# A change to a kernel

A Trainium2 kernel in Tile. Each change is traced through the code before it is run; then its result is given, and at the end why.

## The inputs

From the reference program:

~~~python
D_MODEL = 1024
BATCH = 1
SEQ = 256
DEPTH = 2
DEC_BATCH = 8
DEC_SEQ = 1
PAST_LEN = 256
PAGE_SIZE = 128
HEAD_DIM = D_MODEL // 16
HEADS_PER_GROUP = 4
ATTN_GROUPS = ((128, 1), (512, 4), (2048, 16))
N_GROUPS = len(ATTN_GROUPS)
N_HEADS = N_GROUPS * HEADS_PER_GROUP
ATTN_WIDTH = N_HEADS * HEAD_DIM
POOL_WINDOWS = (2, 4, 8, 16)
POOL_WIDTH = D_MODEL // 4
POOL_GROUP_DIM = POOL_WIDTH // len(POOL_WINDOWS)
POOL_STATE = max(POOL_WINDOWS) - 1
D_FF = ((8 * D_MODEL // 3 + 127) // 128) * 128
N_MOD = 9
IN_WIDTH = 3 * ATTN_WIDTH + POOL_WIDTH + 2 * D_MODEL
EPS = 1e-6
kernel_name = "hybrid_dilated_pool_decoder_step"
_drawn_inputs = setup_inputs
def setup_inputs(seed: int = 0) -> dict:
    key = jax.random.key(seed)
    ks = jax.random.split(key, 32)
    f32 = jnp.float32
    def nrm(k, shape, s):
        return jax.random.normal(k, shape, f32) * s
    def cshape(w):
        return (DEPTH, DEC_BATCH, min(w, PAST_LEN), HEADS_PER_GROUP, HEAD_DIM)
    w0, w1, w2 = ATTN_GROUPS[0][0], ATTN_GROUPS[1][0], ATTN_GROUPS[2][0]
    return {
        'x_prompt': nrm(ks[0], (BATCH, SEQ, D_MODEL), 1.0),
        'x_sample': nrm(ks[1], (DEC_BATCH, DEC_SEQ, D_MODEL), 1.0),
        'cache_k_g0': nrm(ks[2], cshape(w0), 1.0),
        'cache_v_g0': nrm(ks[3], cshape(w0), 1.0),
        'cache_k_g1': nrm(ks[4], cshape(w1), 1.0),
        'cache_v_g1': nrm(ks[5], cshape(w1), 1.0),
        'cache_k_g2': nrm(ks[6], cshape(w2), 1.0),
        'cache_v_g2': nrm(ks[7], cshape(w2), 1.0),
        'state_pool': nrm(ks[8], (DEPTH, DEC_BATCH, POOL_STATE, POOL_WIDTH), 1.0),
        'c_prompt': nrm(ks[9], (BATCH, D_MODEL), 1.0),
        'c_sample': nrm(ks[10], (DEC_BATCH, D_MODEL), 1.0),
        'w_ada': nrm(ks[11], (DEPTH, D_MODEL, N_MOD * D_MODEL), 0.5 * D_MODEL ** -0.5),
        'b_ada': nrm(ks[12], (DEPTH, N_MOD * D_MODEL), 0.02),
        'norm_g': 1.0 + nrm(ks[13], (DEPTH, 3, D_MODEL), 0.02),
        'ffn_w1': nrm(ks[14], (DEPTH, 2, D_MODEL, 2 * D_FF), D_MODEL ** -0.5),
        'ffn_w2': nrm(ks[15], (DEPTH, 2, D_FF, D_MODEL), D_FF ** -0.5),
        'w_in': nrm(ks[16], (DEPTH, D_MODEL, IN_WIDTH), D_MODEL ** -0.5),
        'q_norm_g': 1.0 + nrm(ks[17], (DEPTH, HEAD_DIM), 0.02),
        'k_norm_g': 1.0 + nrm(ks[18], (DEPTH, HEAD_DIM), 0.02),
        'w_oa': nrm(ks[19], (DEPTH, ATTN_WIDTH, D_MODEL), ATTN_WIDTH ** -0.5),
        'pool_w': nrm(ks[20], (DEPTH, len(POOL_WINDOWS), POOL_GROUP_DIM, POOL_GROUP_DIM), POOL_GROUP_DIM ** -0.5),
        'pool_scale': 1.0 + nrm(ks[21], (DEPTH, POOL_WIDTH), 0.02),
        'w_op': nrm(ks[22], (DEPTH, POOL_WIDTH, D_MODEL), POOL_WIDTH ** -0.5),
        'w_out': nrm(ks[23], (DEPTH, D_MODEL, D_MODEL), D_MODEL ** -0.5),
    }
def setup_inputs(seed=0):
    import zlib
    import numpy as np
    out = dict(_drawn_inputs(seed))
    spreads = {}
    factors = {'norm_g': 2.829, 'q_norm_g': 48.531, 'k_norm_g': 8.665, 'pool_scale': 8.0}
    for name, (base, spread) in spreads.items():
        noise = np.random.default_rng([zlib.crc32(name.encode()), seed]).standard_normal(out[name].shape)
        drawn = base * np.exp(spread * noise) if base else spread * noise
        out[name] = __import__('jax').numpy.asarray(drawn.astype(out[name].dtype))
    for name, factor in factors.items():
        out[name] = (out[name] * factor).astype(out[name].dtype)
    return out
~~~

## The kernel

This version passes the check below. Parts that the changes do not touch are left out, as marked.

~~~python
import heapq
from contextlib import ExitStack
import concourse.bass as bass
import concourse.tile as tile
from concourse import mybir
from concourse._compat import with_exitstack
F32 = mybir.dt.float32
F32R = mybir.dt.float32r
I32 = mybir.dt.int32
AF = mybir.ActivationFunctionType
OP = mybir.AluOpType
AX = mybir.AxisListType
PSUM = bass.MemoryType.PSUM
P = 128
D = 1024
# ... lines 16 to 18 left out
NP = 256
NS = 8
NT = NP + NS
# ... lines 22 to 24 left out
PIECES = (([(0, 0, 13)], 0, 13), ([(0, 0, 13)], 13, 13), ([(0, 0, 6), (1, 6, 7)], 26, 13),
# ... lines 26 to 28 left out
          (61, 64, 67, 70, 73), (95, 97, 99, 101, 103, 106, 109, 112, 115, 118), ())
FIRST = ((0, 2), (2, 4), (4, 6), (6, 8))
FIRST_LOADS = (("a", 0), ("w", 0), ("a", 1), ("w", 1), ("a", 2), ("w", 2), ("a", 3), ("w", 3))
FIRST_ORDER = (("warm", 28), ("use", 0, 1), ("warm", 3), ("rms",), ("high", 0), ("high", 1), ("norm", 0), ("low", 0),
               ("low", 2), ("warm", 12), ("use", 1, 1), ("mm", 0, 0), ("low", 1), ("low", 3), ("use", 1, 0), ("high", 2),
               ("norm", 1), ("low", 4), ("high", 3), ("low", 6), ("warm", 8), ("mm", 1, 0), ("use", 2, 1), ("mm", 0, 1),
               ("mm", 1, 1), ("low", 5), ("low", 7), ("use", 2, 0), ("norm", 2), ("warm", 6), ("mm", 2, 0), ("mm", 2, 1),
               ("high", 4), ("low", 8), ("high", 5), ("low", 10), ("low", 9), ("low", 11), ("use", 3, 1), ("mm", 0, 2),
               ("mm", 1, 2), ("use", 3, 0), ("norm", 3), ("mm", 2, 2), ("warm", 3), ("mm", 3, 0), ("mm", 3, 1),
# ... lines 38 to 44 stand in the diff
C_G = C_FM + 2
C_PM = C_G + 16
C_BLK = C_PM + 2
C_NEG = C_BLK + 128
C_SB = C_NEG + 128
C_IW = C_SB + 55
C_LM = C_IW + 2
C_N = C_LM + 1
F_ID = 0
# ... lines 54 to 61 left out
class Clock:
# ... lines 63 to 66 left out
    def free(self, what):
        while self.free_at.get(what, 0.0) > self.t:
            yield min(self.free_at[what] - self.t, 0.3)
    def hold(self, what, eng=None):
        self.free_at[what] = eng.t + self.LATENCY if eng else 1e9
# ... lines 72 to 74 left out
    def run(self, until):
        while self.tasks and self.tasks[0][0] <= until:
            _, n, gen = heapq.heappop(self.tasks)
# ... lines 78 to 87 left out
class Engine:
    def __init__(self, eng, clock, fixed, each):
        self.eng, self.clock, self.fixed, self.each, self.t = eng, clock, fixed, each, 0.0
    def __getattr__(self, name):
        f = getattr(self.eng, name)
        def emit(*a, **k):
            n = 1
            for d in (a[1] if name == "tensor_reduce" else a[0]).shape[1:]:
# ... lines 96 to 101 left out
class Weights:
    RAW, HI, LO = 3, 4, 4
    def __init__(self, nc, act, vec, src, extra, raw_pool, hi_pool, lo_pool, on_tile):
        self.nc, self.A, self.V = nc, act, vec
        self.rp, self.hp, self.lp = raw_pool, hi_pool, lo_pool
        self.on_tile, self.bufs = on_tile, self.HI
        self.src, self.slot, self.tiles = [], [], src.shape[0]
        for t in range(src.shape[0]):
            self.src += extra.get(t, [])
            self.slot.append(len(self.src))
            self.src.append(src[t])
        self.n = len(self.src)
        self.raw, self.hi, self.lo = {}, {}, {}
        self.loaded = self.high = self.low = self.seen = 0
    def load_to(self, n):
        while self.loaded < min(n, self.n):
            t = self.rp.tile([P, 16 * 128], F32, name="wraw")
            self.nc.sync.dma_start(t, self.src[self.loaded])
# ... lines 120 to 123 left out
    def high_to(self, n):
        while self.high < min(n, 2 * self.tiles):
            i = self.high
            self.load_to(self.slot[i // 2] + 1)
            self.hi[i] = self.hp.tile([P, 1024], F32R, name="whi", bufs=self.bufs)
            self.A.copy(self.hi[i], self.half(i))
            self.high += 1
    def low_one(self, n):
        j, c = n // 2, n % 2 * 512
        if j not in self.lo:
            self.lo[j] = self.lp.tile([P, 1024], F32R, name="wlo", bufs=self.bufs)
        self.V.tensor_tensor(self.lo[j][:, c:c + 512], self.half(j)[:, c:c + 512],
                                     self.hi[j][:, c:c + 512].bitcast(F32), op=OP.subtract)
    def low_to(self, n):
        while self.low < min(n, 4 * self.tiles):
            i, c = self.low // 2, self.low % 2 * 512
            self.high_to(i + 1)
            if c == 0:
                self.lo[i] = self.lp.tile([P, 1024], F32R, name="wlo", bufs=self.bufs)
# ... lines 143 to 157 left out
def decoder_step_kernel(ctx: ExitStack, tc: tile.TileContext, wts, ada0, ada, xin, first_in, consts_in, sel_in,
# ... lines 159 to 161 left out
    pool = lambda name, bufs, **kw: ctx.enter_context(tc.tile_pool(name=name, bufs=bufs, **kw))
# ... lines 163 to 171 left out
    ps_ada = pool("ps_ada", 1, space=PSUM)
    ps_sc = pool("ps_sc", 2, space=PSUM)
    ps_tr = pool("ps_tr", 1, space=PSUM)
    ps_oo = pool("ps_oo", 1, space=PSUM)
    ctx.enter_context(tc.manual_schedule())
    clock = Clock()
    V = Engine(nc.vector, clock, 0.07, 1.04e-3)
    A = Engine(nc.scalar, clock, 0.15, 0.86e-3)
    G = Engine(nc.gpsimd, clock, 0.15, 2.2e-3)
# ... lines 181 to 185 left out
    cc = cst.tile([P, C_N], F32, name="cc")
    hs = cst.tile([P, 12, P], F32R, name="hs")
    ident = fc[:, F_ID:F_ID + 128]
    ones_d = cst.tile([P, P], F32, name="ones_d")
    G.memset(ones_d, 1.0 / D)
    sc_t = fc[:, F_C:F_C + KC * 32].rearrange("p (k t) -> p k t", t=32)
    A.activation(sc_t, sc_t, AF.Silu)
# ... lines 193 to 195 left out
    G.memset(acc[:, NT:288], 1.0)
    mods = [modp.tile([P, 9, KC, 9], F32, name="mods") for _ in range(DEPTH)]
    ada_order = [(l, k, q) for l in range(DEPTH) for k in range(9) for q in range(4)][8:]
    in_stream, in_fill = [], []
    for n, (s_, f_) in enumerate(ADA_RUNS):
        in_stream.append([ada_order.pop(0) for _ in range(s_)])
        in_fill += [ada_order.pop(0) for _ in range(f_)]
# ... lines 203 to 206 left out
    def ada_load(n, pool_, tag, bufs):
        for _ in range(n):
            if in_fill:
                a = in_fill.pop(0)
                t = pool_.tile([P, 2, 4, 256], F32, name="araw", tag=tag, bufs=bufs)
                nc.sync.dma_start(t, ada_src(*a).rearrange("p (k c n) -> p k c n", k=2, c=4))
                ada_raw.append((a, t))
    def ada_acc_tile(q, ps_pool, tag):
        if q == 0:
            ada_acc["pa"] = ps_pool.tile([P, 256], F32, name="pa", tag=tag)
        return ada_acc["pa"]
    def ada_use(n, ps_pool=None):
        done = []
        for _ in range(min(n, len(ada_raw))):
            (l, k, q), t = ada_raw.pop(0)
            if ps_pool:
                pa = ada_acc_tile(q, ps_pool, "pa")
            elif len(ada_raw) >= 3 - q:
                pa = ada_acc_tile(q, ps_sc, "sc")
            else:
                pa = ada_acc_tile(q, ps_ada, "pa")
# ... lines 228 to 257 left out
        for _ in ada_steps(*args):
# ... lines 259 to 276 left out
    for kv in range(2):
        copies.append((og0[kv], cg0[kv]))
        for src, dst in ((cg1, og1), (cg2, og2)):
# ... lines 280 to 284 left out
    def on_tile(t):
# ... lines 286 to 290 left out
        if t == 4:
            nc.sync.dma_start(cc, consts_in)
            w = W.raw[W.slot[t]]
            G.tensor_copy(sml.tile([P, 1], F32, name="tab"), w[:, 0:1])
# ... lines 295 to 304 left out
        V.tensor_scalar(t, v.bitcast(I32), 1, None, op0=OP.logical_shift_right)
# ... lines 306 to 310 left out
        V.tensor_tensor(a, a, v, op=OP.mult)
# ... lines 312 to 314 left out
        V.tensor_tensor(a, y, y, op=OP.mult)
        next(side, None)
        V.tensor_tensor(a, a, v, op=OP.mult)
# ... lines 318 to 320 left out
        V.scalar_tensor_tensor(y, a, 5.0, y, op0=OP.add, op1=OP.mult)
# ... lines 322 to 330 left out
    def rms(side=iter(())):
        ps = ps_oo.tile([P, 288], F32, name="oo")
        nc.tensor.matmul(ps, ones_d, acc, start=True, stop=True)
        vt = sml.tile([P, 9, 32], F32, name="vt", bufs=1)
# ... lines 335 to 337 left out
    def rms_rows(vt, side=iter(())):
# ... lines 339 to 354 left out
        V.tensor_tensor(h, hs, sh, op=OP.add)
        yield
        V.tensor_tensor(hs, hs, sh, op=OP.add)
        V.tensor_tensor(lw, hs, h.bitcast(F32), op=OP.subtract)
    def h_scale(l, i, m, rb, t):
        V.scalar_tensor_tensor(t, x[:, m, 0:NP], mods[l][:, 3 * i + 1, m, 0:1], rb[:, 0:NP],
                                       op0=OP.mult, op1=OP.mult)
    def h_shift(l, i, m, hi, t):
        A.activation(hi[:, m, 0:NP], t, AF.Identity, bias=mods[l][:, 3 * i, m, 0:1])
    def h_low(l, i, m, hi, lo, t):
        V.scalar_tensor_tensor(lo[:, m, 0:NP], t, mods[l][:, 3 * i, m, 0:1],
                                       hi[:, m, 0:NP].bitcast(F32), op0=OP.add, op1=OP.subtract)
    def new_h():
        return hp.tile([P, KC, NT], F32R, name="h_hi"), hp.tile([P, KC, NT], F32R, name="h_lo")
    def norm_mod(l, i, fill):
        fill.use(2)
        smp = h_samples(l, i, 0, KC)
        def before():
            if fill.done:
                yield from ada_steps(*fill.done.pop(0))
# ... lines 375 to 377 left out
        vt = rms(side)
        fill.use(5)
        ht = adap.tile([P, KC, NP], F32, name="ht", tag="araw", bufs=2)
        rb = rms_rows(vt, side)
# ... lines 382 to 395 left out
    def block(ps, b, ah, first, ahead=True):
        wh, wl = W.get(b, ahead)
        nc.tensor.matmul(ps, wh, ah, start=first, stop=False)
        nc.tensor.matmul(ps, wl, ah, start=False, stop=False)
        return wh
    def mm(ps, b, ops):
        n = len(ops)
        for k, (ah, al) in enumerate(ops):
            wh = block(ps, b + k, ah, k == 0)
            nc.tensor.matmul(ps, wh, al, start=False, stop=(k == n - 1))
            clock.tick(0.363)
        return b + n
    def mm_late(chunks, ops):
        n = len(ops)
        held = []
        for k, (ah, al) in enumerate(ops):
            for ps, b in chunks:
                held.append((k, ps, block(ps, b + k, ah, k == 0), al))
        for k, ps, wh, al in held:
            nc.tensor.matmul(ps, wh, al, start=False, stop=(k == n - 1))
        clock.tick(0.363 * n * len(chunks))
        return chunks[-1][1] + n
    def act_table(f):
        t = sml.tile([P, 1], F32, name="tab")
        A.activation(t, cst1, f)
    def acc_tile():
        return ps_mm.tile([P, NT], F32, name="mm")
    def residual(l, k, m, ps):
        g = mods[l][:, k, m]
        t = sml.tile([P, NS], F32, name="rs")
        V.scalar_tensor_tensor(x[:, m, 0:NP], ps[:, 0:NP], g[:, 0:1], x[:, m, 0:NP],
                                       op0=OP.mult, op1=OP.add)
        V.tensor_tensor(t, ps[:, NP:NT], g[:, 1:9], op=OP.mult)
        V.tensor_tensor(x[:, m, NP:NT], x[:, m, NP:NT], t, op=OP.add)
# ... lines 430 to 432 left out
    def ffn(l, i, b, h, nxt):
        hh, hl = h
        with tc.tile_pool(name="ffn", bufs=1) as fp:
# ... lines 436 to 444 left out
            def gated(c, pg, pu, s, a):
                A.activation(s, pg, AF.Silu)
                V.tensor_tensor(a, s, pu, op=OP.mult)
                yield min(V.done(), 2.7)
                A.copy(ah[:, c], a)
                yield min(A.done(), 2.7)
                V.tensor_tensor(al[:, c], a, ah[:, c].bitcast(F32), op=OP.subtract)
            for c in range(FC):
                if c < len(ready):
                    pg, pu = ready[c]
                else:
                    pg, pu = acc_tile(), acc_tile()
# ... lines 457 to 463 left out
                s = fp.tile([P, NT], F32, name="fsi", tag="ft", bufs=5)
                a = fp.tile([P, NT], F32, name="fa", tag="ft", bufs=5)
# ... lines 466 to 468 left out
            for m in range(KC):
                py = acc_tile()
# ... lines 471 to 477 left out
    def mixer(l, b, h):
        hh, hl = h
        mp = ctx.enter_context(ExitStack())
        mp_ = mp.enter_context(tc.tile_pool(name="mix", bufs=1))
        ax = ExitStack()
        at = ax.enter_context(tc.tile_pool(name="att", bufs=1))
# ... lines 484 to 490 left out
        rows = at.tile([P, 14, NT], F32, name="rows")
        qn = tg[:, 10:16]
        n16 = 16 + NP
        sqkv = at.tile([P, 9, 64], F32, name="sqkv")
        yq = at.tile([P, NT], F32, name="yq", tag="z")
        def kv_load(src, i):
            _, s0, n = PIECES[i]
            t = at.tile([P, n * 64], F32, name="kv", bufs=2)
            nc.sync.dma_start(t, src[l, :, s0 * 64:(s0 + n) * 64])
            return t
        def qk_chunk(j, ps, ss):
            dst = qn[:, j] if j < 6 else rows[:, j - 6]
            g = qg8[:, l:l + 1] if j < 6 else par[:, R_KG + l:R_KG + l + 1]
            sq = sml.tile([P, NT], F32, name="sq", bufs=4)
            A.activation(sq, ps, AF.Square)
            A.activation(dst, ps, AF.Copy, scale=g)
            st["sq"].append(sq)
            if j % 4 < 3:
                return
            yield A.done()
            i = j // 4
            for c in range(4):
                nc.tensor.matmul(ss[32 * c:32 * c + 32], cc[:, C_BO + 4 - 2 * i:C_BO + 36 - 2 * i], st["sq"].pop(0),
                                 start=(i == 0), stop=(i == 2), tile_position=(0, 32 * c))
# ... lines 515 to 517 left out
        def qk_norm(ss):
            v = at.tile([P, NT], F32, name="vq", tag="s", bufs=4)
            V.tensor_scalar(v, ss, EPS, None, op0=OP.add)
            t = at.tile([P, NT], I32, name="tq", tag="s", bufs=4)
            rsqrt(v, yq, t, t.bitcast(F32))
            yh, ys = [at.tile([P, NT], F32R, name="yr", tag="s", bufs=4) for _ in range(2)]
            V.tensor_copy(yh, yq)
            V.scalar_tensor_tensor(ys, yh.bitcast(F32), cc[:, C_LM:C_LM + 1], yq, op0=OP.mult, op1=OP.add)
            yield V.done()
            for j0 in range(0, 12, 2):
                yield from clock.free("sc")
                pb = [ps_sc.tile([P, NT], F32, name="sc") for _ in range(2)]
                for e in range(2):
                    nc.tensor.matmul(pb[e], hs[:, j0 + e], ys, start=True, stop=True)
                clock.t += 0.25
                for e in range(2):
                    j = j0 + e
                    dst = qn[:, j] if j < 6 else rows[:, j - 6]
                    V.tensor_tensor(dst, dst, pb[e], op=OP.mult)
                clock.hold("sc", V)
# ... lines 538 to 552 stand in the diff
                z = at.tile([P, 3, 4, 2, NS, 2], F32, name="z", tag="z")
                for e in range(2):
                    fm = cc[:, C_FM + e:C_FM + e + 1]
                    for q in range(2):
                        V.tensor_scalar(z[:, :, :, q, :, e],
                                                src[:, c0 + q:c0 + 6:2, NP:NT].unsqueeze(2).to_broadcast([P, 3, 4, NS]),
                                                fm, None, op0=OP.mult)
                yield V.done()
                yield from clock.free("tr")
                pz = ps_tr.tile([P, 3, 64], F32, name="tr")
                for i in range(3):
                    nc.tensor.matmul(pz[:, i], z[:, i].rearrange("p s a b c -> p (s a b c)"),
                                     cc[:, C_I2:C_I2 + 64], start=True, stop=True)
                clock.t += 0.65
                V.tensor_copy(sqkv[:, t:t + 3], pz)
                clock.hold("tr", V)
            s55 = at.tile([P, 55], F32, name="s55")
            for i, (gs, s0, n) in enumerate(PIECES):
                yield from kv_wait()
                kk = kv.pop(0)[0].rearrange("p (s d) -> p s d", d=64)
                for g, a0, n_ in gs:
                    V.tensor_tensor(kk[:, a0:a0 + n_], kk[:, a0:a0 + n_],
                                            sqkv[:, g].unsqueeze(1).to_broadcast([P, n_, 64]), op=OP.mult)
                yield V.done()
                V.tensor_reduce(s55[:, s0:s0 + n], kk, axis=AX.X, op=OP.add)
                clock.spawn(kv_next(), V.done())
            sp = at.tile([P, 3, 64], F32, name="sp")
            V.tensor_tensor(sp, sqkv[:, 3:6], sqkv[:, 0:3], op=OP.mult)
            V.tensor_reduce(s55[:, 52:55], sp, axis=AX.X, op=OP.add)
            V.tensor_tensor(s55, s55, cc[:, C_SB:C_SB + 55], op=OP.add)
            m1 = at.tile([P, 1], F32, name="m1")
            V.tensor_reduce(m1, s55, axis=AX.X, op=OP.max)
            yield V.done()
            yield from clock.free("tr")
            pt = ps_tr.tile([P, P], F32, name="tr")
            nc.tensor.transpose(pt, m1.to_broadcast([P, P]), ident)
            mb = at.tile([P, P], F32, name="mb")
            V.tensor_tensor(mb, pt, cc[:, C_NEG:C_NEG + 128], op=OP.add)
            nm = at.tile([P, 1], F32, name="nm")
            V.tensor_reduce(nm, mb, axis=AX.X, op=OP.max, negate=True)
            clock.hold("tr", V)
            yield V.done()
            p55 = at.tile([P, 55], F32, name="p55")
            l1 = at.tile([P, 1], F32, name="l1")
            A.activation(p55, s55, AF.Exp, bias=nm, accum_out=l1)
            yield A.done()
            yield from clock.free("tr")
            pt = ps_tr.tile([P, 1], F32, name="tr")
            nc.tensor.matmul(pt, cc[:, C_BLK:C_BLK + 128], l1, start=True, stop=True)
            rl = at.tile([P, 1], F32, name="rl")
            V.reciprocal(rl, pt)
            clock.hold("tr", V)
            V.tensor_scalar(p55, p55, rl, None, op0=OP.mult)
            os = at.tile([P, 3, 64], F32, name="os", tag="sp")
            o2 = at.tile([P, 64], F32, name="o2")
            for g in range(3):
                V.tensor_scalar(os[:, g], sqkv[:, 6 + g], p55[:, 52 + g:53 + g], None, op0=OP.mult)
            yield V.done()
            for i, (gs, s0, n) in enumerate(PIECES):
                yield from kv_wait()
                vv = kv.pop(0)[0].rearrange("p (d s) -> p d s", s=n)
                for g, a0, n_ in gs:
                    w = vv[:, :, a0:a0 + n_]
                    V.tensor_tensor(w, w, p55[:, s0 + a0:s0 + a0 + n_].unsqueeze(1).to_broadcast([P, 64, n_]),
                                            op=OP.mult)
                yield V.done()
                for g, a0, n_ in gs:
                    V.tensor_reduce(o2, vv[:, :, a0:a0 + n_], axis=AX.X, op=OP.add)
                    V.tensor_tensor(os[:, g], os[:, g], o2, op=OP.add)
                clock.spawn(kv_next(), V.done())
            zo = at.tile([P, 3, 2, 64], F32, name="zo", tag="z")
            for e in range(2):
                V.tensor_scalar(zo[:, :, e], os, cc[:, C_PM + e:C_PM + e + 1], None, op0=OP.mult)
            yield V.done()
            yield from clock.free("tr")
            po = ps_tr.tile([P, 6, NS], F32, name="tr")
            for g in range(3):
                nc.tensor.matmul(po[:, 2 * g:2 * g + 2].rearrange("p a b -> p (a b)"),
                                 zo[:, g].rearrange("p a b -> p (a b)"),
                                 cc[:, C_G:C_G + 16], start=True, stop=True)
            A.copy(oh[:, :, NP:NT], po)
            clock.hold("tr")
            yield A.done()
            V.tensor_tensor(ol[:, :, NP:NT], po, oh[:, :, NP:NT].bitcast(F32), op=OP.subtract)
            clock.hold("tr", V)
        def prompt(t, hp_):
            nk = t + 1
# ... lines 640 to 705 stand in the diff
            A.copy(dh, of[:, 0:3])
            yield A.done()
            V.tensor_tensor(ol[:, hp_:6:2, q0:q0 + 128], of[:, 0:3], dh.bitcast(F32), op=OP.subtract)
        def pooling():
            sm = at.tile([P, 2, NS], F32, name="sm")
            sa = at.tile([P, 2, 16 + NT], F32, name="sa")
            sb = at.tile([P, 2, 16 + NP], F32, name="sb")
            n = n16
            u = rows[:, 12:14]
            us = u[:, :, NP:NT]
            G.memset(sa[:, :, 0:16], 0.0)
            G.memset(sb[:, :, 0:16], 0.0)
            A.copy(sa[:, :, 16:17], u[:, :, 0:1])
            V.tensor_tensor(sa[:, :, 17:n], u[:, :, 1:NP], u[:, :, 0:NP - 1], op=OP.add)
            yield V.done()
            V.tensor_tensor(sb[:, :, 16:n], sa[:, :, 16:n], sa[:, :, 14:n - 2], op=OP.add)
            yield V.done()
            V.tensor_tensor(sa[:, 1, 16:n], sb[:, 1, 16:n], sb[:, 1, 12:n - 4], op=OP.add)
            V.tensor_tensor(sb[64:, 1, 16:n], sa[64:, 1, 16:n], sa[64:, 1, 8:n - 8], op=OP.add)
            yield V.done()
            for c in range(2):
                for r, src in ((0, sa), (64, sb)):
                    cnt = cc[r:r + 64, C_CNT + c * 16:C_CNT + c * 16 + 16]
                    V.tensor_tensor(src[r:r + 64, c, 16:32], src[r:r + 64, c, 16:32], cnt, op=OP.mult)
                    V.scalar_tensor_tensor(sa[r:r + 64, c, 16:n], src[r:r + 64, c, 16:n],
                                           cc[r:r + 64, C_IW + c:C_IW + c + 1], u[r:r + 64, c, 0:NP],
                                           op0=OP.mult, op1=OP.subtract)
                yield V.done()
            for i, w in enumerate((2, 4, 8, 16)):
                r = 64 * (i % 2)
                V.tensor_reduce(sm[r:r + 64, i // 2], st["state"][r:r + 64, i // 2, :, 16 - w:15],
                                        axis=AX.X, op=OP.add)
            V.tensor_tensor(sm, sm, us, op=OP.add)
            V.tensor_tensor(sm, sm, cc[:, C_IW:C_IW + 2].unsqueeze(2).to_broadcast([P, 2, NS]), op=OP.mult)
            V.tensor_tensor(sa[:, :, n:n + NS], sm, us, op=OP.subtract)
            yield V.done()
# ... lines 742 to 748 stand in the diff
            for c in range(2):
                A.activation(ph[:, c], pp[c], AF.Copy, scale=psc[c])
            yield A.done()
            for c in range(2):
                V.scalar_tensor_tensor(pl[:, c], pp[c], psc[c], ph[:, c].bitcast(F32),
                                               op0=OP.mult, op1=OP.subtract)
            clock.hold("sc", V)
            st["pool"] = True
        def start():
            if st.get("qk") and st.get("v"):
# ... lines 759 to 761 left out
                    clock.spawn(prompt(i // 2, i % 2))
        st = {"scored": 0, "ended": 0, "sq": []}
        kv = []
        def kv_next():
            n = st["kvn"]
            st["kvn"] += 1
            if n < 2 * len(PIECES):
                kv.append((kv_load(ksamp if n < len(PIECES) else vsamp, n % len(PIECES)), clock.t + 6.0))
            yield
# ... lines 771 to 776 stand in the diff
        st["pw"] = at.tile([P, 2, P], F32, name="pw")
        nc.gpsimd.dma_start(st["pw"], poolw_in[l])
        ss = ps_oo.tile([P, NT], F32, name="oo")
        two = [acc_tile(), acc_tile()]
        b = mm_late([(two[0], b), (two[1], b + KC)], hops)
        for j in range(36):
            if j < 2:
                ps = two[j]
            else:
                ps = acc_tile()
                b = mm(ps, b, hops)
            if j in (3, 5):
                clock.spawn(kv_next())
            if j == 26:
                while not st.get("qk"):
                    clock.tick(0.2)
                nc.sync.dma_start(rows_out[l], rows)
            if j == 13:
                act_table(AF.Exp)
            if j < 12:
# ... lines 797 to 803 stand in the diff
                if j == 19:
                    clock.spawn(pooling(), 0.5)
            else:
                while j == 30 and st["scored"] < 4:
                    clock.tick(0.2)
                A.activation(tg[:, j - 20], ps, AF.Tanh, scale=0.5)
        while not st.get("pool"):
            clock.tick(0.2)
        for m in range(KC):
            pp = acc_tile()
            b = mm(pp, b, [(ph[:, k], pl[:, k]) for k in range(2)])
            V.scalar_tensor_tensor(tg[:, 8 + m], tg[:, 8 + m], 1.0, pp, op0=OP.add, op1=OP.mult)
        clock.drain()
        ax.close()
        with tc.tile_pool(name="out", bufs=1) as op_:
            fill.pool = op_
            mh, ml = new_h()
            def merged(m):
                V.tensor_tensor(tg[:, m], tg[:, m], tg[:, 8 + m], op=OP.add)
                yield V.done()
                A.copy(mh[:, m], tg[:, m])
                yield A.done()
                V.tensor_tensor(ml[:, m], tg[:, m], mh[:, m].bitcast(F32), op=OP.subtract)
            for m in range(KC):
                pa = acc_tile()
                b = mm(pa, b, [(oh[:, k], ol[:, k]) for k in range(6)])
                V.scalar_tensor_tensor(tg[:, m], tg[:, m], 1.0, pa, op0=OP.add, op1=OP.mult)
# ... lines 831 to 835 left out
            py = [acc_tile(), acc_tile()]
            b = mm_late([(py[0], b), (py[1], b + KC)], mops)
            for m in range(KC):
                if m > 1:
                    py.append(acc_tile())
# ... lines 841 to 847 left out
    early = [(acc_tile(), acc_tile())]
    if ne > 1:
        early.append((acc_tile(), ps_tr.tile([P, NT], F32, name="tr")))
    if ne > 2:
        early.append(tuple(ps_sc.tile([P, NT], F32, name="sc") for _ in range(2)))
    with tc.tile_pool(name="start", bufs=1) as sp:
        first = {}
        def first_load(j):
            m0, m1 = FIRST[j]
            for k in (1, 0):
                n = KC * 128 * (m1 - m0)
                t = sp.tile([P, n], F32, name="a0", tag=f"a{n}",
                            bufs=2 * sum(m1 - m0 == b - a for a, b in FIRST))
# ... lines 861 to 863 left out
        def first_use(j, k):
            m0, m1 = FIRST[j]
            pa = ps_ada.tile([P, 32 * (m1 - m0)], F32, name="pa")
            t = first.pop((j, k))
            for r in range(KC):
                for c in range(4):
                    nc.tensor.matmul(pa[32 * c:32 * c + 32], sc_t[:, r], t[:, r, c],
                                     start=(r == 0), stop=(r == KC - 1), tile_position=(0, 32 * c))
            return ada_steps(0, k, m0, m1, pa)
        def first_norm(j):
# ... lines 874 to 878 left out
            ts = [sp.tile([P, NP], F32, name="ht", bufs=4) for m in range(m0, m1)]
# ... lines 880 to 885 left out
        def first_products(j, *tiles):
            for t in tiles:
                for e in range(2):
                    for k in range(*FIRST[j]):
                        ps = early[t][e]
                        wh = block(ps, 16 * t + KC * e + k, hi[:, k], k == 0, False)
                        nc.tensor.matmul(ps, wh, lo[:, k], start=False, stop=(k == KC - 1))
        def first_part(step, i, half):
            pools = W.hp, W.lp
            if half // 2 == 2:
                W.hp, W.lp, W.bufs = sp, sp, 2
            step(i)
            W.hp, W.lp, W.bufs = *pools, W.HI
# ... lines 899 to 903 left out
        def warm(n):
            pw = ps_oo.tile([P, 512], F32, name="oo")
            for _ in range(n):
                nc.tensor.matmul(pw, wr[:, 0:P], wr, start=True, stop=True)
        def first_rms():
            vt = rms()
            steps = first_use(0, 0)
            def side():
# ... lines 912 to 914 left out
                yield from steps
            rows_ = rms_rows(vt, side())
            for _ in steps:
# ... lines 918 to 925 left out
        for m in range(KC):
            for _ in sumsq(m):
                pass
        wr = sp.tile([P, 512], F32R, name="wr")
        G.memset(wr.bitcast(F32), 1.0)
        V.tensor_scalar(par[:, R_G:R_PS], par[:, R_G:R_PS], 0.375, None, op0=OP.mult)
        V.tensor_scalar(qg8, par[:, R_QG:R_QG + DEPTH], 0.125, None, op0=OP.mult)
        for op, *a in FIRST_ORDER:
            if op == "use":
                for _ in first_use(*a):
                    pass
            elif op == "rms":
                rb = first_rms()
            else:
                {"warm": warm, "norm": first_norm, "high": first_high, "low": first_low, "mm": first_products}[op](*a)
    clock.t = max(clock.t, V.t - 3.0)
    b, h = early, (hi, lo)
    for l in range(DEPTH):
        b, h = ffn(l, 0, b, h, (l, 1))
        b, h = mixer(l, b, h)
        b, h = ffn(l, 2, b, h, (l + 1, 0) if l + 1 < DEPTH else None)
# ... lines 947 to 962 stand in the diff
    for j in range(12):
        for e in range(2):
            sel[(p // 32 == j % 4) & (p % 16 == 2 * (j // 4) + e), j, e * 64:e * 64 + 64] = 1
    for k in range(2):
        for half in range(2):
            w = 2 ** (2 * k + half + 1)
            cnt = np.minimum(w, np.arange(16) + 1)
            o = C_CNT + k * 16
            c[64 * half:64 * half + 64, o:o + 16] = (np.float32(w) / cnt.astype(np.float32))[None]
            c[64 * half:64 * half + 64, C_IW + k] = 1.0 / w
    c[p, C_I2 + p % 64] = 1
    c[p, C_FM + p // 64] = 1
    r = p % 32
    c[p, C_G + (r // 16) * 8 + (r % 16) // 2] = 1
    c[p, C_PM + p % 2] = 1
    same = (p[:, None] % 32) == (p[None, :] % 32)
# ... lines 979 to 985 stand in the diff
        c[:, C_SB + s0:C_SB + s0 + n] = -sl[4 * g + hh][:, None] * (rows - row)
        c[:, C_SB + 52 + g] = np.where(seg == 0, 0, -big)
    return c, sel
def _first(call):
    import numpy as np
    f = np.zeros((P, F_N), np.float32)
    f[:, F_ID:F_ID + 128] = np.eye(P)
    ct = np.zeros((P, KC, 32), np.float32)
    ct[:, :, :9] = call.T.reshape(KC, P, 9).transpose(1, 0, 2)
    f[:, F_C:] = ct.reshape(P, -1)
    return f
def _sample_rows(caches, l):
    import numpy as np
    out = []
    for g, (s0, n) in enumerate(SEGS):
        a = caches[g][l][:, ::(1, 4, 16)[g]]
        a = a.reshape(NS, 4, n, 2, 2, 64).transpose(1, 3, 0, 4, 2, 5)
        out.append(a.reshape(P, n, 64))
    return np.concatenate(out, axis=1)
def kernel(**inputs):
    import numpy as np
    import concourse.bacc as _bacc
    import concourse.tile as _tile
    from concourse import mybir as _mybir
    from concourse.bass_utils import run_bass_kernel_spmd as _run
    a = {k: np.asarray(v) for k, v in inputs.items()}
    def blocks(w, order):
        k, m = w.shape
        t = w.reshape(k // P, P, m // P, P)
        return t.transpose(*order)
    def tiles(w):
        w = w.reshape(-1, 16, P, P)
        return w.transpose(0, 2, 1, 3).reshape(-1, P, 2048)
    stream = []
    for l in range(DEPTH):
        for f in range(2):
            w1 = a["ffn_w1"][l, f].reshape(KC, P, 2, FC, P).transpose(3, 2, 0, 1, 4)
            w2 = blocks(a["ffn_w2"][l, f], (2, 0, 1, 3))
            if f == 1:
                stream.append(tiles(blocks(a["w_in"][l], (2, 0, 1, 3))))
                stream.append(tiles(blocks(a["w_op"][l], (2, 0, 1, 3))))
                stream.append(tiles(blocks(a["w_oa"][l], (2, 0, 1, 3))))
                stream.append(tiles(blocks(a["w_out"][l], (2, 0, 1, 3))))
            stream.append(tiles(w1))
            stream.append(tiles(w2))
    wts = np.concatenate(stream, axis=0)
    wa = a["w_ada"].reshape(DEPTH, KC, P, 9, 8, 4, 32)
    ada = wa.reshape(DEPTH, 4, 2, P, 9, 8, 4, 32).transpose(0, 4, 1, 3, 2, 6, 5, 7).reshape(DEPTH * 36, P, 2048)
# ... lines 1034 to 1040 stand in the diff
    par[:, R_G:R_QG] = a["norm_g"].reshape(DEPTH * 24, P).T
    par[:, R_QG:R_KG] = np.tile(a["q_norm_g"], (1, 2)).T
    par[:, R_KG:R_PS] = np.tile(a["k_norm_g"], (1, 2)).T
    par[:, R_PS:] = a["pool_scale"].reshape(DEPTH * 2, P).T
    poolw = np.zeros((DEPTH, P, 2, P), np.float32)
    for l in range(DEPTH):
        for g in range(4):
            r = 64 * (g % 2)
            poolw[l, r:r + 64, g // 2, r:r + 64] = a["pool_w"][l, g]
    call = np.concatenate([a["c_prompt"], a["c_sample"]], axis=0)
    ck = [a[f"cache_k_g{g}"] for g in range(3)]
    cv = [a[f"cache_v_g{g}"] for g in range(3)]
    ksamp = np.stack([_sample_rows(ck, l).reshape(P, -1) for l in range(DEPTH)])
    vsamp = np.stack([np.concatenate([_sample_rows(cv, l)[:, s0:s0 + n].transpose(0, 2, 1).reshape(P, -1)
                                      for _, s0, n in PIECES], axis=1) for l in range(DEPTH)])
    state = a["state_pool"].transpose(0, 3, 1, 2).reshape(DEPTH, 2, P, NS, 15).transpose(0, 2, 1, 3, 4)
    lb = DEPTH * NS
    moved = {
        "cg0": np.stack([c[0][:, :, 1:].reshape(lb, 4, 8128) for c in (ck, cv)]),
        "cg1": np.stack([c[1].reshape(lb, 8, 8192) for c in (ck, cv)]),
        "cg2": np.stack([c[2].reshape(lb, 8, 8192) for c in (ck, cv)]),
        "cpool": a["state_pool"][:, :, 1:].reshape(lb, 14 * 256),
# ... lines 1063 to 1066 left out
    outs = {"y": (P, KC, NT), "rows": (DEPTH, P, 14, NT),
            "og0": moved["cg0"].shape, "og1": moved["cg1"].shape, "og2": moved["cg2"].shape,
            "opool": moved["cpool"].shape}
    nc = _bacc.Bacc("TRN2", target_bir_lowering=False, num_devices=1, dynamic_dma_scratch_size=8192)
    f32 = _mybir.dt.float32
    arrays, args = {}, []
    for name, v in ins.items():
        v = np.ascontiguousarray(v)
        arrays[f"in_{name}_dram"] = v
        args.append(nc.dram_tensor(f"in_{name}_dram", v.shape, f32, kind="ExternalInput").ap())
    for name, shape in outs.items():
        args.append(nc.dram_tensor(f"out_{name}_dram", shape, f32, kind="ExternalOutput").ap())
    with _tile.TileContext(nc) as tc:
# ... lines 1080 to 1090 stand in the diff
        for i in range(2):
            prompt.append(kv[i][:, None, NP - keep:NP, g])
            new = kv[i][:, NP:, g][:, :, None]
            old = got[f"og{g}"][i].reshape(DEPTH, NS, (127, 256, 256)[g], 4, 64)
            sample.append(np.concatenate([old, new], axis=2))
    pool_p = u[:, None, NP - 15:NP]
    pool_s = np.concatenate([got["opool"].reshape(DEPTH, NS, 14, 256), u[:, NP:][:, :, None]], axis=2)
    out = [y_p, y_s, *prompt, pool_p, *sample, pool_s]
    return tuple(np.ascontiguousarray(o) for o in out)
~~~

## The check

Each version is built for the chip and then run in the instruction-level simulator with its race detector on. The run must end, and the outputs must be finite and agree with the reference within bounds. A version can fail by a data race, a semaphore race, a deadlock, NaN or inf, wrong values, a read of memory that it has not written, or a refusal by the build. The simulator fills memory that was never written with NaN and refuses most reads of bytes that still belong to an earlier tile. Tile gives a tile its slot at its first write; tiles of one tag take their slots in the order in which the code first writes them, while other ready work may be reordered; a deadlock over slots is found when the kernel is built. The race detector takes semaphore waits and drains, with what follows from them, as order. Queue order serves between TensorE's matmuls and transposes, except in the row-tile case below; on another engine it does not order a compute instruction's write after an earlier compute instruction's read, whatever the distance. It also counts as data races, when nothing orders them, two engines on one PSUM bank and 32-partition quadrant, reads included; two matmuls from different row tiles of one tiling mode into one bank and quadrant; and two Pool instructions in which different Q7 cores both read or both write the same 16 partitions, the cores being counted from each operand's start partition. A wait on an engine's compute instruction covers its earlier compute instructions. Most reads of SBUF or PSUM bytes last written under another tensor's name are refused, padding included.

## Change 1, to the kernel above

~~~diff
--- before.py
+++ after.py
@@ -38,7 +38,7 @@
                ("mm", 3, 2), ("high", 6), ("low", 12), ("low", 13), ("high", 7), ("low", 14), ("low", 15))
 SLOPES = [2.0 ** (-8.0 * h / 12) for h in range(1, 13)]
 C_DIST = 0
-C_BO = C_DIST + 3 * 256
+C_BO = C_DIST + 256 + 384
 C_CNT = C_BO + 36
 C_I2 = C_CNT + 2 * 16
 C_FM = C_I2 + 64
@@ -538,15 +538,16 @@
             st["qk"] = True
             start()
         def v_rows():
-            vt = st["vt"] = at.tile([P, 2, 768], F32, name="vt")
-            for c in range(0, 6, 2):
+            va = st["va"] = at.tile([P, 2, 256], F32, name="va")
+            vb = st["vb"] = at.tile([P, 4, 2, 128], F32, name="vb")
+            for c in range(3):
                 yield from clock.free("tr")
-                pt = ps_tr.tile([P, 2, 2, 128], F32, name="tr")
-                for t in range(2):
-                    for e in range(2):
-                        nc.tensor.transpose(pt[:, t, e], rows[:, 6 + c + e, t * 128:t * 128 + 128], ident)
+                pt = ps_tr.tile([P, 4, 128], F32, name="tr")
+                for i in range(4):
+                    src = rows[:, 6 + i % 2, i // 2 * 128:i // 2 * 128 + 128] if c == 0 else st["vg"][:, c - 1, i].rearrange("p g k -> p (g k)")
+                    nc.tensor.transpose(pt[:, i], src, ident)
                 clock.t += 0.65
-                A.copy(vt[:, :, c * 128:c * 128 + 256].rearrange("p t (e d) -> p t e d", e=2), pt)
+                A.copy(va.rearrange("p t (h d) -> p (t h) d", h=2) if c == 0 else vb[:, :, c - 1], pt)
                 clock.hold("tr", A)
         def sample():
             for src, c0, t in ((qn, 0, 0), (rows, 0, 3), (rows, 6, 6)):
@@ -640,66 +641,76 @@
             u = 2 * t + hp_
             while st["scored"] < u or st["ended"] < u - 1:
                 yield 0.4
-            q0 = t * 128
-            s = [at.tile([P, 3, nk * 128], F32, name="s", bufs=4) for _ in range(2)]
-            for gs in ((0, 1, 2),) if t == 0 else ((0, 1), (2,)):
-                yield from clock.free("sc")
-                sc = [ps_sc.tile([P, len(gs), nk * 128], F32, name="sc") for _ in range(2)]
-                for i, g in enumerate(gs):
-                    c = 2 * g + hp_
+            q0, w0 = t * 128, nk * 128
+            w = w0 + 128
+            s = at.tile([P, 2, w], F32, name="s", tag="sw", bufs=2)
+            by4 = rows[:, 0:6, 0:NP].rearrange("p c (t a j) -> p c a t j", t=2, a=4)
+            yield from clock.free("sc")
+            sc = [ps_sc.tile([P, w], F32, name="sc") for _ in range(2)]
+            for e in range(2):
+                r = 64 * e
+                nc.tensor.matmul(sc[e][:, 0:w0], qn[r:r + 64, hp_, q0:q0 + 128], rows[r:r + 64, hp_, 0:w0],
+                                 start=True, stop=True, tile_position=(r, 0))
+            for g in (1, 2):
+                for a in range(4):
                     for e in range(2):
-                        r = 64 * e
-                        nc.tensor.matmul(sc[e][:, i], qn[r:r + 64, c, q0:q0 + 128], rows[r:r + 64, c, 0:nk * 128],
-                                         start=True, stop=True, tile_position=(r, 0))
-                clock.t += 0.22 * nk * len(gs) + 0.25
-                for i, g in enumerate(gs):
-                    d0 = C_DIST + g * 256 + (0 if t else 128)
-                    for e in range(2):
-                        V.scalar_tensor_tensor(s[e][:, g], cc[:, d0:d0 + nk * 128], -SLOPES[4 * g + 2 * hp_ + e],
-                                                       sc[e][:, i], op0=OP.mult, op1=OP.add)
-                clock.hold("sc", V)
+                        r, m = 64 * e, 32 * a
+                        nc.tensor.matmul(sc[e][m:m + 32, w0 + 64 * g - 64:w0 + 64 * g],
+                                         qn[r:r + 64, 2 * g + hp_, q0 + m:q0 + m + 32], by4[r:r + 64, 2 * g + hp_, a],
+                                         start=True, stop=True, tile_position=(r, m))
+            clock.t += 0.22 * nk + 0.55
+            d0 = C_DIST + 256 * t
+            for e in range(2):
+                V.scalar_tensor_tensor(s[:, e], cc[:, d0:d0 + w], -SLOPES[2 * hp_ + e], sc[e],
+                                               op0=OP.mult, op1=OP.add)
+            clock.hold("sc", V)
             st["scored"] += 1
             nm = at.tile([P, 2], F32, name="pnm", bufs=2)
             l1 = at.tile([P, 2], F32, name="pl1", bufs=2)
             rl = at.tile([P, 2], F32, name="prl", bufs=2)
-            for e in range(2):
-                V.tensor_reduce(nm[:, e:e + 1], s[e], axis=AX.XY, op=OP.max, negate=True)
+            V.tensor_reduce(nm, s, axis=AX.X, op=OP.max, negate=True)
             yield V.done()
             for e in range(2):
-                A.activation(s[e], s[e], AF.Exp, bias=nm[:, e:e + 1], accum_out=l1[:, e:e + 1])
+                A.activation(s[:, e], s[:, e], AF.Exp, bias=nm[:, e:e + 1], accum_out=l1[:, e:e + 1])
             yield A.done()
             V.reciprocal(rl, l1)
             for e in range(2):
-                sf = s[e].rearrange("p g k -> p (g k)")
-                for q in range(nk):
-                    yield from clock.free("tr")
-                    pt = ps_tr.tile([P, 3, 128], F32, name="tr")
-                    for i in range(3):
-                        k0 = (3 * q + i) * 128
-                        nc.tensor.transpose(pt[:, i], sf[:, k0:k0 + 128], ident)
-                    clock.t += 0.45
-                    A.copy(sf[:, 384 * q:384 * q + 384], pt.rearrange("p a b -> p (a b)"))
-                    clock.hold("tr", A)
+                yield from clock.free("tr")
+                pt = ps_tr.tile([P, nk + 1, 128], F32, name="tr")
+                for i in range(nk + 1):
+                    nc.tensor.transpose(pt[:, i], s[:, e, i * 128:i * 128 + 128], ident)
+                clock.t += 0.11 * nk + 0.25
+                A.copy(s[:, e], pt.rearrange("p a b -> p (a b)"))
+                clock.hold("tr", A)
             yield A.done()
             yield from clock.free("oo")
-            po = ps_oo.tile([P, 4, 128], F32, name="oo")
-            for g in range(3):
-                for kt in range(nk):
+            po = ps_oo.tile([P, 3, 128], F32, name="oo")
+            pb = acc_tile()[:, 0:128]
+            for a in range(4):
+                for g, out in ((0, po[:, 1]), (1, pb)):
                     for e in range(2):
-                        h_ = 4 * g + 2 * hp_ + e
-                        nc.tensor.matmul(po[64 * e:64 * e + 64, g], st["vt"][:, kt, h_ * 64:h_ * 64 + 64],
-                                         s[e][:, g, kt * 128:kt * 128 + 128], start=(kt == 0), stop=(kt == nk - 1),
-                                         tile_position=(0, 64 * e))
+                        r, d = 64 * g, 64 * e
+                        nc.tensor.matmul(out[d:d + 64, 32 * a:32 * a + 32], st["vb"][r:r + 64, a, hp_, d:d + 64],
+                                         s[r:r + 64, e, w0 + 32 * a:w0 + 32 * a + 32],
+                                         start=True, stop=True, tile_position=(r, d))
             for e in range(2):
-                nc.tensor.matmul(po[64 * e:64 * e + 64, 3], rl[:, e:e + 1].to_broadcast([P, 64]), ident,
+                nc.tensor.matmul(po[64 * e:64 * e + 64, 2], rl[:, e:e + 1].to_broadcast([P, 64]), ident,
                                  start=True, stop=True, tile_position=(0, 64 * e))
-            clock.t += 0.66 * nk + 0.45
+            for kt in range(nk):
+                for e in range(2):
+                    d = 64 * e
+                    nc.tensor.matmul(po[d:d + 64, 0], st["va"][:, kt, hp_ * 128 + d:hp_ * 128 + d + 64],
+                                     s[:, e, kt * 128:kt * 128 + 128], start=(kt == 0), stop=(kt == nk - 1),
+                                     tile_position=(0, d))
+            clock.t += 0.22 * nk + 0.8
             st["ended"] += 1
             of = at.tile([P, 4, 128], F32, name="of", bufs=2)
-            A.copy(of[:, 3], po[:, 3])
+            A.copy(of[:, 3], po[:, 2])
             clock.hold("oo")
             yield A.done()
-            V.tensor_tensor(of[:, 0:3], po[:, 0:3], of[:, 3].unsqueeze(1).to_broadcast([P, 3, 128]), op=OP.mult)
+            by = of[:, 3].unsqueeze(1)
+            V.tensor_tensor(of[:, 0:2], po[:, 0:2], by.to_broadcast([P, 2, 128]), op=OP.mult)
+            V.tensor_tensor(of[:, 2], pb, of[:, 3], op=OP.mult)
             clock.hold("oo", V)
             yield V.done()
             dh = oh[:, hp_:6:2, q0:q0 + 128]
@@ -742,7 +753,11 @@
             yield from clock.free("sc")
             pp = [ps_sc.tile([P, NT], F32, name="sc") for _ in range(2)]
             for c in range(2):
-                nc.tensor.matmul(pp[c], st["pw"][:, c], sa[:, c, 16:], start=True, stop=True)
+                for t in range(2):
+                    by4 = sa[:, c, 16 + 128 * t:144 + 128 * t].rearrange("p (j a) -> p a j", a=4)
+                    nc.tensor.matmul(pp[c][:, 128 * t:128 * t + 128].rearrange("p (a j) -> p a j", a=4),
+                                     st["pw"][:, c], by4, start=True, stop=True)
+                nc.tensor.matmul(pp[c][:, NP:NT], st["pw"][:, c], sa[:, c, n:n + NS], start=True, stop=True)
             clock.t += 0.9
             clock.hold("sc")
             psc = [par[:, R_PS + l * 2 + c:R_PS + l * 2 + c + 1] for c in range(2)]
@@ -771,6 +786,7 @@
         def kv_wait():
             while not kv or kv[0][1] > clock.t:
                 yield 0.3
+        st["vg"] = at.tile([P, 2, 4, 2, 64], F32, name="vg")
         st["kvn"] = 0
         st["state"] = at.tile([P, 2, NS, 15], F32, name="state")
         nc.gpsimd.dma_start(st["state"], state[l])
@@ -797,7 +813,15 @@
                 clock.spawn(qk_chunk(j, ps, ss))
                 clock.run(clock.t)
             elif j < 20:
-                A.copy(rows[:, j - 6], ps)
+                if j < 18:
+                    A.copy(rows[:, j - 6], ps)
+                    if j > 13:
+                        G.tensor_copy(st["vg"][:, j % 2, :, (j - 14) // 2].rearrange("p a (t k) -> p t a k", t=2),
+                                      rows[:, j - 6, 0:NP].rearrange("p (t a k) -> p t a k", t=2, a=4))
+                else:
+                    A.copy(rows[:, j - 6, 0:NP].rearrange("p (t j a) -> p t j a", t=2, a=4),
+                           ps[:, 0:NP].rearrange("p (t a j) -> p t j a", t=2, a=4))
+                    A.copy(rows[:, j - 6, NP:NT], ps[:, NP:NT])
                 if j == 17:
                     st["v"] = True
                     start()
@@ -947,16 +971,26 @@
         if l + 1 == DEPTH:
             for o, i in copies:
                 nc.sync.dma_start(o, i)
+def _positions():
+    import numpy as np
+    return np.arange(NP).reshape(2, 32, 4).transpose(0, 2, 1).reshape(NP)
 def _constants():
     import numpy as np
     c = np.zeros((P, C_N), np.float32)
     sel = np.zeros((P, 12, P), np.float32)
     p = np.arange(P)
     big = np.float32(1e30)
-    for g, (win, dil) in enumerate(((128, 1), (512, 4), (2048, 16))):
-        diff = (128 + p)[:, None] - np.arange(256)[None, :]
-        ok = (diff >= 0) & (diff <= win) & (diff % dil == 0)
-        c[:, C_DIST + g * 256:C_DIST + g * 256 + 256] = np.where(ok, diff, big)
+    pos = _positions()
+    sl = np.array(SLOPES, np.float32)
+    o = C_DIST
+    for t in range(2):
+        q = pos[128 * t + p][:, None]
+        for g, (win, dil) in enumerate(((128, 1), (512, 4), (2048, 16))):
+            key = pos[None, :128 * t + 128] if g == 0 else np.arange(64)[None, :] * 4 + q % 4
+            diff = q - key
+            ok = (diff >= 0) & (diff <= win) & (diff % dil == 0)
+            c[:, o:o + key.shape[1]] = np.where(ok, diff * (sl[4 * g] / sl[0]), big)
+            o += key.shape[1]
     c[p, C_BO + 4 + p // 64] = 1.0 / 64
     c[p, C_BO + 20 + p // 64] = 1.0 / 64
     c[p % 32 >= 16, C_LM] = -1
@@ -979,7 +1013,6 @@
     c[:, C_BLK:C_BLK + 128] = same
     c[:, C_NEG:C_NEG + 128] = np.where(same, 0, -big)
     seg, hh = p // 32, 2 * (r // 16) + p % 2
-    sl = np.array(SLOPES, np.float32)
     for g, (s0, n) in enumerate(SEGS):
         dil, rows = (1, 4, 16)[g], (128, 256, 256)[g]
         row = dil * (seg[:, None] * n + np.arange(n)[None, :])
@@ -1034,7 +1067,7 @@
     ada0 = np.concatenate([wa[0, :, :, k, m0:m1].transpose(1, 0, 3, 2, 4).reshape(P, -1)
                            for m0, m1 in FIRST for k in (1, 0)], axis=1)
     ada = ada[8:]
-    xall = np.concatenate([a["x_prompt"][0], a["x_sample"][:, 0]], axis=0)
+    xall = np.concatenate([a["x_prompt"][0, _positions()], a["x_sample"][:, 0]], axis=0)
     xin = xall.T.reshape(KC, P, NT).transpose(1, 0, 2)
     par = np.zeros((P, R_N), np.float32)
     par[:, R_B:R_G] = a["b_ada"].reshape(DEPTH * 72, P).T
@@ -1080,11 +1113,13 @@
         decoder_step_kernel(tc, *args)
     r = _run(nc, [arrays], core_ids=[0])
     got = {name: np.asarray(r.results[0][f"out_{name}_dram"]) for name in outs}
-    y = got["y"].transpose(1, 0, 2).reshape(D, NT).T
+    back = np.concatenate([np.argsort(_positions()), np.arange(NP, NT)])
+    y = got["y"].transpose(1, 0, 2).reshape(D, NT).T[back]
     y_p, y_s = y[:NP].reshape(1, NP, D), y[NP:].reshape(NS, 1, D)
     rows = got["rows"].transpose(0, 2, 1, 3).reshape(DEPTH, 14 * P, NT).transpose(0, 2, 1)
     kv = [rows[:, :, :768].reshape(DEPTH, NT, 3, 4, 64), rows[:, :, 768:1536].reshape(DEPTH, NT, 3, 4, 64)]
     u = rows[:, :, 1536:]
+    kv = [t[:, back] for t in kv]
     prompt, sample = [], []
     for g in range(3):
         keep = (128, 256, 256)[g]
~~~

### Trace

1. The diff in its order, without judgement.
 - `C_BO = C_DIST + 256 + 384`: the distance table goes from 768 to 640 columns of `cc`.
 - `v_rows`: `vt` becomes `va` [P,2,256] and `vb` [P,4,2,128]; bank `tr`.
 - `prompt`: scores into two `sc` banks, `s` [P,2,w] under the new tag `sw`, one `tr` evacuation per head, products into `oo` and a `ps_mm` tile `pb`.
 - `pooling`: three matmuls per chunk into `sc`.
 - `st["vg"]` [P,2,4,2,64], a new SBUF tile.
 - The j loop: a Pool copy into `vg` for j = 14..17, a reordered copy of `rows` 12 and 13.
 - `_positions`, `_constants`, input row order, output row order.

2. Is the permutation consistent? `_positions` maps index 128t+32a+j to position 128t+4j+a. Index 0 is position 0, index 33 is position 5, index 255 is position 255. `xall` takes rows in that order and `argsort` in `back` inverts it for `y` and both `kv` arrays. `u` is taken from `rows` without `back`. For j = 18 and 19 the copy writes `(t j a)` from PSUM `(t a j)`, which is natural order, so `u` needs no inversion. Consistent.

3. Does the table match the scores? For t=0 the blocks are 128+64+64 = 256 columns; for t=1 they are 256+64+64 = 384. `d0 = C_DIST + 256 * t` gives 0 and 256, and the sum of 640 equals the new `C_BO`. For groups 1 and 2, `by4[..., a]` lists keys (t,j) of residue a, position 4(32t+j)+a; the table's key is `arange(64)*4 + q % 4`, and query block a has residue a. At t=0 the keys of the second half have negative differences and take `big`. The scale `sl[4g]/sl[0]` times `SLOPES[2*hp_+e]` equals the slope of head 4g+2hp+e. `sl` is defined before both its uses. This holds.

4. Do score matmuls from different row tiles meet in a bank? e chooses both the row start `r = 64 * e` and the tile `sc[e]`, so bank e only sees row tile 64e, for the 128-column mode and the 32-column mode alike. Operand starts r match `tile_position`, and output start m = 0, 32, 64, 96 matches its column. Every matmul is `start=True, stop=True`, so cleared bits cost no partial sum. All w columns are written: w0, then 64 and 64, with four 32-partition blocks each.

5. Softmax and transposes. `V.tensor_reduce(nm, s, axis=AX.X ...)` takes [P,2,w] to [P,2]; the joint maximum is over all three groups per head. `pt` is [P,nk+1,128], 1536 bytes at nk=2, within a bank; it matches w = 256 and 384. After evacuation, the last 128 columns hold g1 keys in partitions 0-63 and g2 keys in 64-127.

6. Do the values match that layout? For j=14..17, `rows` 8..11 are (g1,hp0), (g1,hp1), (g2,hp0), (g2,hp1); `j % 2` and `(j - 14) // 2` give hp and g. The copy views are [P,2,4,32] on both sides, SBUF only, so Pool may do it; both operands start at partition 0, so cores keep their own partitions. All four copies stand before `st["v"] = True` at j=17, so `vg` is complete before a transpose. Transposing `vg[:, c-1, i]` gives partitions (g k), stored in `vb[:, a, hp]`. `va` takes i = 2t+h, matching `(t h)`.

7. Products and banks. g=0 in the loop (group 1) uses row tile 0 into `po[:,1]`; the other uses row tile 64 into `pb`. Could those meet? They are tiles of different pools, hence different banks. The later writes to `po` have K=128, row start 0. Does a `start` clear an open group? `po[:,0]` is last: kt=0 for e=0 and e=1 on different quadrants, then kt=1; no other `start` comes between. The Trainium skill's PSUM page says a first matmul clears bits over bank and written quadrants, and this order respects that.

8. Readers. `A.copy(of[:, 3], po[:, 2])` precedes the V multiply that reads `of[:,3]`, so A and V do not share the `oo` bank at once. `pb` is read only by V, one PSUM input. `of[:,0:3]` is filled as g0, g1, g2.

9. Can `pb` starve the main stream of slots? Four pools of 1+2+1+1 banks leave at most three for `ps_mm`, whose line is left out. `pb` is first written inside a tick of `mm`, while one `ps` is accumulating. Its reader follows after one `A.done()` yield and needs only `po`, `pb` and `of`, all issued already. The next `ps` can take another slot or the one whose A reader precedes it. No cycle appears in the printed lines.

10. `sw` with two slots: u=2 writes only after `ended` ≥ 1, set after u=0's last matmul on `s`. Tag `s` keeps four slots for `vq`, `tq` and two `yr`, one for each.

11. Could a prompt read `vb` before `v_rows` wrote it? hp=0 needs passes 0 and 1, hp=1 pass 2. Each pass is about 0.65 + 0.6 plus latency. Prompt 0 must score, reduce, exponentiate and take `tr` twice before its products; prompt 1 comes after. The spawn order in `start` is left out; the printed timing favours `v_rows`, without an explicit flag.

12. Pooling: `by4` reads natural data as (a j), and `pp` is written at (a j), so output is permuted as `x` is. Samples go to 256..263 from `sa` 272..279, all written.

13. Space: `s` at four slots falls from 12288 to 4224 bytes, `sw` adds 6144, `va`+`vb` equal `vt`'s 6144, `vg` adds 4096, `cc` drops 512: about 1.6 KiB net. The total cannot be formed from the printed lines.

14. Weighing: index maps, masks, banks and row tiles close. What stays open is the space total, and the pacing of step 11. The riskiest new access is the row-tile-64 product, closed by `(1, pb)` giving it its own bank. The forecast is a pass.

Verdict before the run: it passes the check (chance of passing: 73 in 100).

### Result

The version passed the check. It also gave the right result on a Trainium2 chip.

## Why change 1 passed

A near version deadlocked:

~~~text
DeadlockException: Deadlock detected!
Tile kv_4168 (needed by I-4169, InstDMACopy from kernel.py::499) is waiting for a slot of tag 'kv' (without tag= or offset=, a tile's tag is its name) of pool 'att' (bufs=2); all of that tag's slots are held by kv_3286, kv_3360.
Tile pb_4054 (needed by I-4057, InstMatmult from kernel.py::693) is waiting for a slot of tag 'pa' of pool 'ps_ada' (bufs=1); all of that tag's slots are held by pa_3063.
If the tiles on a line above must be live at the same time, raise bufs= for their tag or give some of them another tag.
  line 1112, in kernel: with _tile.TileContext(nc) as tc:
~~~

From that version to this one:

~~~diff
--- before.py
+++ after.py
@@ -686,5 +686,5 @@
             yield from clock.free("oo")
             po = ps_oo.tile([P, 3, 128], F32, name="oo")
-            pb = ps_ada.tile([P, 128], F32, name="pb", tag="pa")
+            pb = acc_tile()[:, 0:128]
             for a in range(4):
                 for g, out in ((0, po[:, 1]), (1, pb)):
~~~

The riskiest new place is the output tile `pb`: it needs a PSUM slot in the middle of the stream. `acc_tile()` takes it from `ps_mm`, tag `mm`. There each printed chunk is evacuated by its own reader, and `pb` by `V.tensor_tensor(of[:, 2], pb, of[:, 3], op=OP.mult)`. Nothing that reader needs comes from later in the stream.

The near version differed only in `ps_ada.tile([P, 128], F32, name="pb", tag="pa")`. `ps_ada` has one slot. `ada_use` puts an accumulator there when `len(ada_raw) >= 3 - q` fails, so too few of its four pieces are loaded to finish it in that call. `ada_acc_tile` makes the tile at `q == 0` and returns it for later pieces, so it stays live across calls.

The message says so: `pb_4054`, needed by matmul I-4057, waits while `pa_3063` holds the only slot. Likely, the matmuls that would finish `pa_3063` come later on TensorE, behind I-4057. `kv_4168` waits on `kv_3286` and `kv_3360`; likely their Vector readers, or the modulation loads behind that DMA on `nc.sync`, complete the cycle. The message does not print those edges.

The deciding rule comes from code and message: a one-slot tag held by an unfinished accumulation cannot serve work issued before its end.

The trace in hindsight. The forecast was right. Step 9 decided it: it asked whether `pb` can starve for a slot and closed it with the early evacuation in `ps_mm`; it did not consider the open accumulator in `ps_ada`, which the near version hit. The recount agrees: 640 table columns, 1536 bytes per `pt`, 1664 bytes net in step 13.

Step 9 rested on the left-out `ps_mm` line, with at most 8 - 5 = 3 banks. Step 11 leaned on timing with `start` and the latency constant left out. The passing run settles the space doubt, and for this build the order of `vb` before its readers; the right result on the chip agrees.

To carry over. When a new PSUM tile is placed in an existing pool and tag, check whether another tile of that tag stays open across calls, and whether the work that ends it is issued after the new tile's first write.
